# A change to a kernel

A Trainium2 kernel in Tile for eight cores. Each change is traced through the code before it is run; then its result is given, and at the end why.

## The inputs

From the reference program:

~~~python
D_MODEL = 1024
BATCH = 1
SEQ = 256
DEPTH = 1
ATT_HEADS = 8
ATT_HEAD_DIM = D_MODEL // ATT_HEADS
ATT_WIDTH = ATT_HEADS * ATT_HEAD_DIM
MOBA_BLOCK = 256
MOBA_TOPK = 3
Q_CHUNK = 16
REL_BUCKETS = 32
REL_MAX_DIST = 128
ML_HEADS = 4
ML_HEAD_DIM = D_MODEL // ML_HEADS
ML_WIDTH = ML_HEADS * ML_HEAD_DIM
ML_CHUNK = 64
CONV_WIDTH = 4
EPS = 1e-6
NEG_INF = -1e30
SPLIT = [ATT_WIDTH] * 4 + [ML_WIDTH] * 5 + [ML_HEADS, ML_HEADS] + [D_MODEL, D_MODEL]
D_IN = sum(SPLIT)
SPLIT_IDX = tuple(int(i) for i in np.cumsum(SPLIT)[:-1])
kernel_name = 'moba_mlstm_gated_hybrid'
_drawn_inputs = setup_float32
def setup_float32(seed: int = 0) -> dict:
    key = jax.random.key(0)
    ks = jax.random.split(key, 18)
    f32 = jnp.float32
    def nrm(k, shape, s):
        return jax.random.normal(k, shape, f32) * s
    D = D_MODEL
    return {
        'x': nrm(ks[0], (BATCH, SEQ, D), 1.0),
        'c': nrm(ks[1], (BATCH, D), 1.0),
        'w_ada': nrm(ks[2], (DEPTH, D, 3 * D), 0.5 * D ** -0.5),
        'b_ada': nrm(ks[3], (DEPTH, 3 * D), 0.02),
        'norm_w': 1.0 + nrm(ks[4], (DEPTH, D), 0.02),
        'w_in': nrm(ks[5], (DEPTH, D, D_IN), D ** -0.5),
        'q_norm_w': 1.0 + nrm(ks[6], (DEPTH, ATT_HEAD_DIM), 0.02),
        'k_norm_w': 1.0 + nrm(ks[7], (DEPTH, ATT_HEAD_DIM), 0.02),
        'rel_bias': nrm(ks[8], (REL_BUCKETS, ATT_HEADS), 0.5),
        'conv_w': nrm(ks[9], (DEPTH, CONV_WIDTH, 2 * ML_WIDTH), CONV_WIDTH ** -0.5),
        'conv_b': nrm(ks[10], (DEPTH, 2 * ML_WIDTH), 0.02),
        'b_igate': nrm(ks[11], (DEPTH, ML_HEADS), 0.1),
        'b_fgate': jnp.linspace(3.0, 6.0, ML_HEADS, dtype=f32)[None, :] + nrm(ks[12], (DEPTH, ML_HEADS), 0.1),
        'ml_norm_w': 1.0 + nrm(ks[13], (DEPTH, ML_WIDTH), 0.02),
        'w_att_proj': nrm(ks[14], (DEPTH, ATT_WIDTH, D), ATT_WIDTH ** -0.5),
        'w_ml_proj': nrm(ks[15], (DEPTH, ML_WIDTH, D), ML_WIDTH ** -0.5),
        'w_out': nrm(ks[16], (DEPTH, D, D), D ** -0.5),
    }
def setup_float32(seed=0):
    import zlib
    import numpy as np
    out = dict(_drawn_inputs(seed))
    spreads = {}
    factors = {'b_ada': 3.751,
     'norm_w': 8.0,
     'q_norm_w': 8.0,
     'k_norm_w': 8.0,
     'rel_bias': 2.821,
     'conv_b': 8.0,
     'b_igate': 8.0,
     'ml_norm_w': 8.0}
    for name, (base, spread) in spreads.items():
        noise = np.random.default_rng([zlib.crc32(name.encode()), seed]).standard_normal(out[name].shape)
        drawn = base * np.exp(spread * noise) if base else spread * noise
        out[name] = __import__('jax').numpy.asarray(drawn.astype(out[name].dtype))
    for name, factor in factors.items():
        out[name] = (out[name] * factor).astype(out[name].dtype)
    return out
def setup_inputs():
    return {k: jnp.asarray(v).astype(jnp.bfloat16) for k, v in setup_float32(0).items()}
~~~

## The kernel

This version passes the check below.

~~~python
import numpy as np
from concourse import bass, mybir
BF = mybir.dt.bfloat16
F32 = mybir.dt.float32
ALU = mybir.AluOpType
ACTF = mybir.ActivationFunctionType
AX = mybir.AxisListType
ALL8 = ("core_a", "core_b", "hbm")
PAIR = ("core_a", "core_b")
BIG = 1e30
EPS = 1e-6
def input_shard_spec():
    return {
        "c": (None, ALL8),
        "w_ada": (None, ALL8, None),
        "w_att_proj": (None, None, ALL8),
        "w_ml_proj": (None, None, ALL8),
        "w_out": (None, None, ALL8),
        "rel_bias": (None, PAIR),
        "ml_norm_w": (None, PAIR),
    }
def _bucket(n):
    nf = np.maximum(n, 1).astype(np.float32)
    large = 16 + (np.log(nf / np.float32(16)) / np.float32(np.log(8.0)) * np.float32(16)).astype(np.int32)
    return np.where(n < 16, n, np.minimum(large, 31))
def _onehot():
    d = 255 - np.arange(512)
    oh = np.zeros((33, 512), np.float32)
    b = _bucket(np.maximum(d, 0))
    for m in range(512):
        if d[m] >= 0:
            oh[b[m], m] = -1.0
        else:
            oh[32, m] = 1.0
    return oh
def kernel(tc, ins, outs):
    nc = tc.nc
    with (
        tc.sbuf_pool(name="c", bufs=1) as cp,
        tc.sbuf_pool(name="w", bufs=1) as wp,
        tc.psum_pool(name="ps", bufs=1) as pp,
    ):
        ada_all = cp.tile([128, 8, 16], F32, name="ada_all")
        adg_all = cp.tile([128, 8, 8], F32, name="adg_all")
        gat = [cp.tile([128, 8, 2, 128], BF, name=f"gat{t}") for t in range(2)]
        ygat = [cp.tile([128, 8, 128], BF, name=f"ygat{t}") for t in range(2)]
        ofin = [cp.tile([128, 8, 128], BF, name=f"ofin{t}") for t in range(2)]
        tick = cp.tile([128, 8, 1], F32, name="tick")
        shared = [ada_all[:], adg_all[:], tick[:]] + [a[:] for g in (gat, ygat, ofin) for a in g]
        with tc.collective(replica_groups=[list(range(8))], shared_outs=shared, sems=9) as cc:
            with tc.manual_schedule():
                _body(tc, nc, ins, outs[0][0], cp, wp, pp, cc, ada_all, adg_all, gat, ygat, ofin, tick)
def _body(tc, nc, ins, out, cp, wp, pp, cc, ada_all, adg_all, gat, ygat, ofin, tick):
    import ml_dtypes
    V, S, P, T = nc.vector, nc.scalar, nc.gpsimd, nc.tensor
    x = ins["x"][0]
    w_in = ins["w_in"][0].rearrange("(k p) n -> p k n", p=128)
    oh_c = nc.inline_tensor(_onehot().astype(ml_dtypes.bfloat16), "oh_c")
    sems = cc.sems
    def sb(shape, dt, name):
        return cp.tile(shape, dt, name=name)
    def pf(name, b):
        return pp.tile([128, 512], F32, name=name, tag=f"b{b}")
    def ph(name, b):
        return pf(name, b)[:, 0:256]
    def bcast(dst, src, sem, pat):
        return cc.remote_dma_broadcast_einops(dst, src, remote_sem=sem, repeat=pat)
    ccol = sb([128, 1], BF, "ccol")
    wada = wp.tile([128, 3072], BF, name="wada")
    rows = sb([32, 128], BF, "rows")
    rows2 = sb([16, 128], BF, "rows2")
    rows3 = sb([8, 128], BF, "rows3")
    xt = sb([128, 2, 1024], BF, "xt")
    xv = x.rearrange("(t p) d -> p t d", p=128)
    sy = nc.sync
    sy.dma_start(out=wada[:, 0:2048], in_=ins["w_ada"][0][:, 0:2048])
    sy.dma_start(out=ccol[:], in_=ins["c"].rearrange("o (p q) -> p (o q)", q=1))
    sy.dma_start(out=rows[8:32, :], in_=ins["b_ada"].rearrange("o (k p) -> (o k) p", p=128))
    sy.dma_start(out=rows[0:8, :], in_=ins["norm_w"].rearrange("o (k p) -> (o k) p", p=128))
    sy.dma_start(out=xt[:, 0, :], in_=xv[:, 0, :])
    sy.dma_start(out=xt[:, 1, :], in_=xv[:, 1, :])
    zer = sb([128, 256], BF, "zer")
    V.memset(zer[:], 0.0)
    big1 = sb([128, 1], F32, "big1")
    V.memset(big1[:], 3e38)
    actw = sb([128, 1], F32, "actw")
    S.activation(out=actw[:], in_=big1[:], func=ACTF.Exp, scale=-1.0)
    pid = nc.partition_id()
    par = pid % 2
    j = pid // 2
    base = j * 256 + (1 - par) * 4096
    cw = ins["conv_w"][0].rearrange("t (s n) -> (t s) n", s=2)
    for c in range(2):
        sy.dma_start(out=rows2[8 * c : 8 + 8 * c, :], in_=cw[:, bass.ds(j * 256 + c * 128, 128)])
    wif = wp.tile([128, 8, 8], BF, name="wif")
    gb = sb([1, 8], BF, "gb")
    sy.dma_start(out=gb[:, 0:4], in_=ins["b_igate"][:, :])
    sy.dma_start(out=gb[:, 4:8], in_=ins["b_fgate"][:, :])
    ones = sb([128, 256], BF, "ones")
    V.memset(ones[:], 1.0)
    onesf = sb([128, 128], F32, "onesf")
    V.memset(onesf[:], 1.0)
    rel = sb([33, 2], BF, "rel")
    V.memset(rel[:], BIG)
    ub = sb([128, 4, 259], BF, "ub")
    V.memset(ub[:, :, 0:3], 0.0)
    vs = sb([128, 2, 257], BF, "vs")
    V.memset(vs[:, :, 256:257], 1.0)
    rsc = sb([1, 256], F32, "rsc")
    V.memset(rsc[:], 0.0)
    def asel(out_, in_, cmp_, fill, base_, step):
        P.affine_select(out=out_, in_=in_, pattern=[[step, 128]], compare_op=cmp_, fill=fill, base=base_, channel_multiplier=-step if base_ == 0 else 1)
    ohs = sb([33, 512], BF, "ohs")
    P.dma_start(out=ohs[:], in_=oh_c[:, :])
    P.dma_start(out=rel[0:32, :], in_=ins["rel_bias"][:, :])
    ident = sb([128, 128], BF, "ident")
    asel(ident[:], zer[:, 0:128], ALU.not_equal, 1.0, 0, -1)
    mhalf = sb([128, 8], F32, "mhalf")
    P.memset(mhalf[:], -0.5)
    ident32 = sb([128, 128], BF, "ident32")
    asel(ident32[:], zer[:, 0:128], ALU.not_equal, 32.0, 0, -1)
    P.dma_start(out=rows3[2:3, :], in_=ins["q_norm_w"][:, :])
    P.dma_start(out=rows3[3:4, :], in_=ins["k_norm_w"][:, :])
    P.dma_start(out=rows3[0:2, :], in_=ins["ml_norm_w"].rearrange("o (k p) -> (o k) p", p=128))
    identf = sb([128, 128], F32, "identf")
    V.tensor_copy(identf[:], ident[:])
    def warm(n, h):
        pw = ph(f"pw{nc.next_id()}", h)
        for _ in range(n):
            T.matmul(pw[:], lhsT=zer[:, 0:128], rhs=zer[:], start=True, stop=True)
    warm(11, 7)
    pcols = ph("pcols", 0)
    pada = ph("pada", 1)
    T.matmul(pcols[:, 0:32], lhsT=rows[:], rhs=ident[0:32, 0:32], start=True, stop=True)
    cols = sb([128, 32], F32, "cols")
    V.tensor_copy(cols[:], pcols[:, 0:32])
    for m in range(16):
        T.matmul(pada[:, m : m + 1], lhsT=wada[:, m * 128 : (m + 1) * 128], rhs=ccol[:], start=True, stop=True)
    ada_mine = sb([128, 16], F32, "ada_mine")
    am = V.scalar_tensor_tensor(out=ada_mine[:], in0=cols[:, 8:24], scalar=0.125, in1=pada[:, 0:16], op0=ALU.mult, op1=ALU.add)
    inc = bcast(ada_all[:], ada_mine[:], sems[0], "R p f -> S p R f")
    ss = sb([128, 2], F32, "ss")
    rst = sb([128, 2], F32, "rst")
    dg = sb([128, 2, 128], BF, "dg")
    sq = sb([128, 2, 1024], BF, "sq")
    cols2 = sb([128, 16], F32, "cols2")
    warm(8, 7)
    pe_ = pf("pe_", 3)
    T.matmul(pe_[0:2, :], lhsT=rel[:], rhs=ohs[:], start=True, stop=True)
    pcols2 = ph("pcols2", 2)
    T.matmul(pcols2[:, 0:16], lhsT=rows2[:], rhs=ident[0:16, 0:16], start=True, stop=True)
    warm(10, 7)
    ss2 = sb([128, 2, 2], F32, "ss2")
    for t in range(2):
        S.activation(out=sq[:, t, 0:512], in_=xt[:, t, 0:512], func=ACTF.Square, accum_out=ss2[:, t, 0:1])
        xh = xt[:, t, 512:1024]
        V.tensor_tensor_reduce(out=sq[:, t, 512:1024], in0=xh, in1=xh, scale=1.0, scalar=1024 * EPS, op0=ALU.mult, op1=ALU.add, accum_out=ss2[:, t, 1:2])
        V.tensor_add(ss[:, t : t + 1], ss2[:, t, 0:1], ss2[:, t, 1:2])
        P.tensor_tensor(out=rst[:, t : t + 1], in0=ss[:, t : t + 1], in1=mhalf[:, 0:1], op=ALU.pow)
    V.tensor_copy(cols2[:], pcols2[:, 0:16])
    ers = sb([2, 512], BF, "ers")
    S.copy(out=ers[:], in_=pe_[0:2, :])
    hank = sb([128, 2, 256], BF, "hank")
    wt = {}
    def load(name, cols_, n):
        w = wp.tile([128, 8, n], BF, name=name)
        d = sy.dma_start(out=w[:], in_=cols_)
        wt[name] = w
        return d
    first = load("w0", w_in[:, :, bass.ds(base, 256)], 256)
    tc.add_manual_dep(
        first.ins, am.ins.name, mybir.DependencyInfo(mybir.DependencyClass.Sync, mybir.DependencyReason.DATA), reason="exchange first"
    )
    sy.dma_start(out=wif[:], in_=w_in[:, :, 9216:9224])
    load("w1", w_in[:, :, bass.ds(base + 1024, 256)], 256)
    cbv = ins["conv_b"].rearrange("o (s n) -> o s n", s=2)
    for i in range(2):
        sy.dma_start(out=rows3[4 + 2 * i : 6 + 2 * i, :], in_=cbv[:, i, bass.ds(j * 256, 256)].rearrange("o (c p) -> (o c) p", p=128))
    for h in range(2):
        e_ = ers[h : h + 1, :]
        sy.dma_start(out=hank[:, h, :], in_=bass.AP(tensor=e_.tensor, offset=e_.offset, ap=[list(e_.ap[0]), [1, 128], [1, 256]]))
    load("w4", w_in[:, :, bass.ds(base + 4096, 256)], 256)
    load("w2", w_in[:, :, bass.ds(base + 2048, 256)], 256)
    sy.dma_start(out=wada[:, 2048:3072], in_=ins["w_ada"][0][:, 2048:3072])
    load("w3", w_in[:, :, bass.ds(base + 3072, 256)], 256)
    load("wga", w_in[:, :, bass.ds(pid * 128 + 9224, 128)], 128)
    load("wgm", w_in[:, :, bass.ds(pid * 128 + 10248, 128)], 128)
    load("watt", ins["w_att_proj"][0].rearrange("(k p) n -> p k n", p=128), 128)
    load("wml", ins["w_ml_proj"][0].rearrange("(k p) n -> p k n", p=128), 128)
    load("wout", ins["w_out"][0].rearrange("(k p) n -> p k n", p=128), 128)
    cdiag = sb([128, 16, 128], BF, "cdiag")
    def diag(e, i):
        if e is S:
            S.activation(out=cdiag[:, i, :], in_=ident[:], func=ACTF.Copy, scale=cols2[:, i : i + 1])
        else:
            e.tensor_scalar(out=cdiag[:, i, :], in0=ident[:], scalar1=cols2[:, i : i + 1], scalar2=None, op0=ALU.mult)
    cc.wait_inc(sems[0], inc, acquire=[ada_all[:]])
    ada = sb([128, 24], F32, "ada")
    V.tensor_reduce(out=ada[:, 0:16], in_=ada_all[:].rearrange("p r c -> p c r"), axis=AX.X, op=ALU.add)
    acol = sb([128, 8], F32, "acol")
    V.scalar_tensor_tensor(out=acol[:], in0=ada[:, 8:16], scalar=1.0, in1=cols[:, 0:8], op0=ALU.add, op1=ALU.mult)
    for i in range(4):
        diag(S, 2 * i)
    for t in range(2):
        V.tensor_scalar(out=dg[:, t, :], in0=ident32[:], scalar1=rst[:, t : t + 1], scalar2=None, op0=ALU.mult)
    diag(V, 8)
    diag(V, 10)
    diag(V, 12)
    hT = sb([128, 8, 256], BF, "hT")
    for k2 in range(4):
        px = pf(f"px{k2}", (4, 5, 6, 0)[k2])
        for kk in range(2):
            k = 2 * k2 + kk
            for t in range(2):
                T.matmul(px[:, kk * 256 + t * 128 : kk * 256 + (t + 1) * 128], lhsT=xt[:, t, k * 128 : (k + 1) * 128], rhs=dg[:, t, :], start=True, stop=True)
        for kk in range(2):
            k = 2 * k2 + kk
            src = px[:, kk * 256 : (kk + 1) * 256]
            if k2 % 2 == 0:
                V.tensor_scalar(out=hT[:, k, :], in0=src, scalar1=acol[:, k : k + 1], scalar2=ada[:, k : k + 1], op0=ALU.mult, op1=ALU.add)
            else:
                S.activation(out=hT[:, k, :], in_=src, func=ACTF.Identity, scale=acol[:, k : k + 1], bias=ada[:, k : k + 1])
    KO = (0, 2, 1, 3, 4, 6, 5, 7)
    tri = sb([128, 128], BF, "tri")
    asel(tri[:], zer[:, 0:128], ALU.is_ge, BIG, 0, 1)
    anti = sb([128, 128], BF, "anti")
    asel(anti[:], zer[:, 0:128], ALU.not_equal, 1.0, -127, 1)
    trib = sb([128, 128], BF, "trib")
    asel(trib[:], ones[:, 0:128], ALU.is_ge, 0.0, 0, 1)
    mine = [sb([128, 2, 128], BF, f"mine{t}") for t in range(2)]
    z2 = sb([128, 2, 256], BF, "z2")
    thz = sb([128, 2, 256], BF, "thz")
    cols3 = sb([128, 8], F32, "cols3")
    def proj_T(p_, w, c0):
        for k in range(8):
            T.matmul(p_, lhsT=w[:, k, c0 : c0 + 128], rhs=hT[:, k, :], start=(k == 0), stop=(k == 7))
    def proj_n(p_, w, t):
        for k in range(8):
            T.matmul(p_, lhsT=hT[:, k, t * 128 : (t + 1) * 128], rhs=w[:, k, :], start=(k == 0), stop=(k == 7))
    def silu2_z(pz, c):
        S.activation(out=thz[:, c, :], in_=pz[:], func=ACTF.Tanh, scale=0.5)
        V.scalar_tensor_tensor(out=z2[:, c, :], in0=thz[:, c, :], scalar=1.0, in1=pz[:], op0=ALU.add, op1=ALU.mult)
    def get_cols3(h):
        p3 = ph(f"p3{nc.next_id()}", h)
        T.matmul(p3[:, 0:8], lhsT=rows3[:], rhs=ident[0:8, 0:8], start=True, stop=True)
        V.tensor_copy(cols3[:], p3[:, 0:8])
    gsel = sb([128, 1], F32, "gsel")
    gdg = sb([128, 128], BF, "gdg")
    gbc = sb([128, 128], BF, "gbc")
    wog = wp.tile([128, 8, 128], BF, name="wog")
    hcb = sb([128, 4], F32, "hcb")
    adg_mine = sb([128, 8], F32, "adg_mine")
    def ada_gate(b):
        padg = ph(f"padg{b}", b)
        for m in range(8):
            T.matmul(padg[:, m : m + 1], lhsT=wada[:, (16 + m) * 128 : (17 + m) * 128], rhs=ccol[:], start=True, stop=True)
        V.scalar_tensor_tensor(out=adg_mine[:], in0=cols[:, 24:32], scalar=0.125, in1=padg[:, 0:8], op0=ALU.mult, op1=ALU.add)
        return bcast(adg_all[:], adg_mine[:], sems[1], "R p f -> S p R f")
    thg = sb([128, 2, 256], BF, "thg")
    sg = sb([128, 2, 256], BF, "sg")
    def gates_y(b0, b1):
        pg = [ph(f"pg0{b0}", b0), ph(f"pg1{b1}", b1)]
        proj_T(pg[0][:], wt["wga"], 0)
        proj_T(pg[1][:], wt["wgm"], 0)
        for g in range(2):
            S.activation(out=thg[:, g, :], in_=pg[g][:], func=ACTF.Tanh, scale=0.5)
            V.tensor_scalar(out=sg[:, g, :], in0=thg[:, g, :], scalar1=0.5, scalar2=0.5, op0=ALU.mult, op1=ALU.add)
    def gate_prep(b):
        V.tensor_reduce(out=ada[:, 16:24], in_=adg_all[:].rearrange("p r c -> p c r"), axis=AX.X, op=ALU.add)
        V.tensor_copy(gsel[:], ada[:, bass.ds(pid + 16, 1)])
        V.tensor_scalar(out=gdg[:], in0=ident[:], scalar1=gsel[:, 0:1], scalar2=None, op0=ALU.mult)
        pgt = ph(f"pgt{nc.next_id()}", b)
        T.matmul(pgt[:, 0:128], lhsT=ones[:, 0:128], rhs=gdg[:], start=True, stop=True)
        S.copy(out=gbc[:], in_=pgt[:, 0:128])
    def gate_w(k0, k1):
        for k in range(k0, k1):
            V.tensor_mul(wog[:, k, :], wt["wout"][:, k, :], gbc[:])
    def send(t):
        return bcast(gat[t][:], mine[t][:], sems[2 + t], "R p c t -> S p R c t")
    with tc.If(par < 1, preferred_fallthrough_block=False) as cmp:
        pq = [ph("pq0", 2), ph("pq1", 3)]
        pk = [ph("pk0", 4), ph("pk1", 5)]
        pif = [ph("pif0", 7), ph("pif1", 1)]
        def gates_if(k, last):
            for t in range(2):
                T.matmul(pif[t][:, 0:8], lhsT=hT[:, k, t * 128 : (t + 1) * 128], rhs=wif[:, k, :], start=False, stop=last)
        for n, k in enumerate(KO):
            for c in range(2):
                T.matmul(pq[c][:], lhsT=wt["w0"][:, k, c * 128 : (c + 1) * 128], rhs=hT[:, k, :], start=(n == 0), stop=(n == 7))
            if n == 3:
                for t in range(2):
                    T.matmul(pif[t][:, 0:8], lhsT=ones[0:1, 0:128], rhs=gb[:], start=True, stop=False)
            if n >= 3:
                gates_if(KO[n - 3], False)
        for n in range(5, 8):
            gates_if(KO[n], n == 7)
        for i in range(8):
            diag(P, 2 * i + 1)
        diag(V, 14)
        def evac(sI, c):
            V.tensor_copy(ub[:, 2 * sI + c, 3:259], (pq, pk)[sI][c][:])
        gs = sb([128, 2, 2], F32, "gs")
        for t in range(2):
            V.tensor_copy(gs[:, t, :].rearrange("p (g o) -> p g o", o=1), pif[t][:, 0:8].rearrange("p (g h) -> p g h", g=2)[:, :, bass.ds(j, 1)])
        fv = gs[:, :, 1]
        ab = sb([128, 2], F32, "ab")
        V.scalar_tensor_tensor(out=ab[:], in0=fv, scalar=-1.0, in1=fv, op0=ALU.mult, op1=ALU.max)
        evac(0, 0)
        evac(0, 1)
        ex = sb([128, 2], F32, "ex")
        S.activation(out=ex[:], in_=ab[:], func=ACTF.Exp, scale=-1.0)
        ln = sb([128, 2], F32, "ln")
        S.activation(out=ln[:], in_=ex[:], func=ACTF.Ln, bias=1.0)
        actw2 = sb([128, 1], F32, "actw2")
        S.activation(out=actw2[:], in_=zer[:, 0:1], func=ACTF.Silu)
        proj_T(pk[0][:], wt["w1"], 0)
        evac(1, 0)
        get_cols3(1)
        proj_T(pk[1][:], wt["w1"], 128)
        evac(1, 1)
        lf = sb([128, 2], F32, "lf")
        lp = sb([128, 2, 2], BF, "lp")
        V.scalar_tensor_tensor(out=lf[:], in0=fv, scalar=0.0, in1=ln[:], op0=ALU.min, op1=ALU.subtract)
        V.tensor_copy(lp[:, :, 0], lf[:])
        V.tensor_sub(lp[:, :, 1], lf[:], lp[:, :, 0])
        mlw = sb([128, 2], F32, "mlw")
        V.tensor_scalar(out=mlw[:], in0=cols3[:, 0:2], scalar1=float(8.0 / np.sqrt(1024 * EPS)), scalar2=None, op0=ALU.mult)
        pc = [[ph("pcq0", 6), ph("pcq1", 0)], [ph("pck0", 2), ph("pck1", 3)]]
        def conv(sI, c):
            pcc = pc[sI][c][:]
            for tap in range(4):
                T.matmul(pcc, lhsT=cdiag[:, 8 * c + 2 * tap + sI, :], rhs=ub[:, 2 * sI + c, tap : tap + 256], start=(tap == 0), stop=(tap == 3))
        qk = sb([128, 2, 2, 256], BF, "qk")
        def act(sI, c):
            i = 2 * sI + c
            S.activation(out=qk[:, sI, c, :], in_=pc[sI][c][:], func=ACTF.Silu, bias=cols3[:, 4 + i : 5 + i])
        conv(0, 0)
        act(0, 0)
        conv(0, 1)
        act(0, 1)
        conv(1, 0)
        act(1, 0)
        pF = ph("pF", 7)
        T.matmul(pF[:, 0:2], lhsT=trib[:], rhs=lp[:, 0, :], start=True, stop=True)
        T.matmul(pF[:, 2:4], lhsT=trib[:], rhs=lp[:, 1, :], start=True, stop=False)
        T.matmul(pF[:, 2:4], lhsT=ones[:, 0:128], rhs=lp[:, 0, :], start=False, stop=True)
        Fc = sb([128, 2], F32, "Fc")
        V.tensor_reduce(out=Fc[:], in_=pF[:, 0:4].rearrange("p (t i) -> p t i", i=2), axis=AX.X, op=ALU.add)
        gg = sb([128, 2], F32, "gg")
        gh = sb([128, 2], BF, "gh")
        V.tensor_sub(gh[:], gs[:, :, 0], Fc[:])
        V.tensor_sub(gg[:], gs[:, :, 0], Fc[:])
        conv(1, 1)
        act(1, 1)
        S.activation(out=actw2[:], in_=zer[:, 0:1], func=ACTF.Exp)
        prow = ph("prow", 1)
        for t in range(2):
            T.matmul(prow[0:1, t * 128 : (t + 1) * 128], lhsT=gh[:, t : t + 1], rhs=ident[:], start=True, stop=True)
        Mr = sb([1, 256], BF, "Mr")
        V.tensor_tensor_scan(out=Mr[:], data0=prow[0:1, :], data1=rsc[:], initial=0.0, op0=ALU.max, op1=ALU.max)
        gcol = sb([128, 2], F32, "gcol")
        V.tensor_scalar(out=gcol[:], in0=gg[:], scalar1=float(-np.log(16.0)), scalar2=None, op0=ALU.add)
        pv = [ph("pv0", 5), ph("pv1", 3)]
        po = [ph("po0", 0), ph("po1", 2)]
        proj_n(pv[0][:], wt["w2"], 0)
        S.copy(out=vs[:, 0, 0:256], in_=pv[0][:])
        incg = ada_gate(3)
        pM = pf("pM", 4)
        one1 = ones[0:1, 0:128]
        T.matmul(pM[:, 0:128], lhsT=one1, rhs=Mr[:, 0:128], start=True, stop=False)
        T.matmul(pM[:, 0:128], lhsT=ident[:], rhs=tri[:], start=False, stop=True)
        T.matmul(pM[:, 128:256], lhsT=one1, rhs=Mr[:, 128:256], start=True, stop=True)
        T.matmul(pM[:, 256:384], lhsT=one1, rhs=Mr[:, 128:256], start=True, stop=False)
        T.matmul(pM[:, 256:384], lhsT=ident[:], rhs=tri[:], start=False, stop=True)
        for t in range(2):
            T.matmul(pF[:, 4 + t : 5 + t], lhsT=Mr[:, t * 128 : (t + 1) * 128], rhs=ones[0:1, 0:1], start=True, stop=True)
        pS = pf("pS", 6)
        for c in range(2):
            T.matmul(pS[:, 0:256], lhsT=qk[:, 1, c, 0:128], rhs=qk[:, 0, c, :], start=(c == 0), stop=(c == 1))
        for c in range(2):
            T.matmul(pS[:, 256:384], lhsT=qk[:, 1, c, 128:256], rhs=qk[:, 0, c, 128:256], start=(c == 0), stop=(c == 1))
        dmat = sb([128, 384], F32, "dmat")
        S.activation(out=dmat[:, 0:256], in_=pM[:, 0:256], func=ACTF.Exp, scale=-1.0, bias=gcol[:, 0:1])
        S.activation(out=dmat[:, 256:384], in_=pM[:, 256:384], func=ACTF.Exp, scale=-1.0, bias=gcol[:, 1:2])
        fm = sb([128, 2], F32, "fm")
        V.tensor_add(fm[:], Fc[:], pF[:, 4:6])
        V.tensor_scalar(out=fm[:], in0=fm[:], scalar1=-2.0, scalar2=None, op0=ALU.mult)
        flo = sb([128, 2], F32, "flo")
        pn = [pf("pn0", 1), pf("pn1", 5)]
        sT = sb([128, 384], BF, "sT")
        tho = sb([128, 2, 256], BF, "tho")
        u = sb([128, 2, 256], BF, "u")
        usq = sb([128, 2, 256], BF, "usq")
        d_ = sb([128, 4], F32, "d_")
        ssu = sb([128, 2], F32, "ssu")
        rr = sb([128, 2], F32, "rr")
        dgu = sb([128, 2, 128], BF, "dgu")
        S.activation(out=flo[:], in_=fm[:], func=ACTF.Exp)
        V.tensor_mul(sT[:], pS[:, 0:384], dmat[:])
        proj_n(po[0][:], wt["w4"], 0)
        S.activation(out=tho[:, 0, :], in_=po[0][:], func=ACTF.Tanh, scale=0.5)
        T.matmul(pn[0][:, 0:257], lhsT=sT[:, 0:128], rhs=vs[:, 0, :], start=True, stop=True)
        proj_n(pv[1][:], wt["w2"], 1)
        def utail(t):
            den = pn[t][:, 256:257]
            V.scalar_tensor_tensor(out=u[:, t, :], in0=tho[:, t, :], scalar=1.0, in1=pn[t][:, 0:256], op0=ALU.add, op1=ALU.mult)
            V.tensor_scalar(out=d_[:, 2 + t : 3 + t], in0=den, scalar1=den, scalar2=flo[:, t : t + 1], op0=ALU.mult, op1=ALU.max)
            V.tensor_tensor_reduce(out=usq[:, t, :], in0=u[:, t, :], in1=u[:, t, :], scale=float(1.0 / (1024 * EPS)), scalar=d_[:, 2 + t : 3 + t], op0=ALU.mult, op1=ALU.add, accum_out=ssu[:, t : t + 1])
            P.tensor_tensor(out=rr[:, t : t + 1], in0=ssu[:, t : t + 1], in1=mhalf[:, 0:1], op=ALU.pow)
        utail(0)
        S.copy(out=vs[:, 1, 0:256], in_=pv[1][:])
        proj_n(po[1][:], wt["w4"], 1)
        S.activation(out=tho[:, 1, :], in_=po[1][:], func=ACTF.Tanh, scale=0.5)
        T.matmul(pn[1][:, 0:257], lhsT=sT[:, 128:256], rhs=vs[:, 0, :], start=True, stop=False)
        T.matmul(pn[1][:, 0:257], lhsT=sT[:, 256:384], rhs=vs[:, 1, :], start=False, stop=True)
        pz = [ph("pz0", 6), ph("pz1", 4)]
        pu = [ph("pu0", 0), ph("pu1", 3)]
        def upart(t):
            V.tensor_scalar(out=dgu[:, t, :], in0=ident[:], scalar1=rr[:, t : t + 1], scalar2=None, op0=ALU.mult)
            for c in range(2):
                T.matmul(pu[t][:, c * 128 : (c + 1) * 128], lhsT=u[:, t, c * 128 : (c + 1) * 128], rhs=dgu[:, t, :], start=True, stop=True)
        def uout(t):
            for c in range(2):
                V.scalar_tensor_tensor(out=mine[t][:, c, :], in0=pu[t][:, c * 128 : (c + 1) * 128], scalar=mlw[:, c : c + 1], in1=z2[:, c, t * 128 : (t + 1) * 128], op0=ALU.mult, op1=ALU.mult)
        upart(0)
        utail(1)
        proj_T(pz[0][:], wt["w3"], 0)
        silu2_z(pz[0], 0)
        proj_T(pz[1][:], wt["w3"], 128)
        upart(1)
        silu2_z(pz[1], 1)
        uout(0)
        uout(1)
        inc_g = [send(t) for t in range(2)]
        gates_y(2, 7)
    with cmp.Else():
        wqk = sb([128, 1], F32, "wqk")
        pq = [ph("bq0", 2), ph("bq1", 3)]
        pk = [ph("bk0", 4), ph("bk1", 5)]
        pr = ph("pr", 7)
        prk = [ph("prk0", 1), ph("prk1", 2)]
        khl = sb([128, 2, 2, 256], BF, "khl")
        qhl = sb([128, 2, 2, 256], BF, "qhl")
        ksq = sb([128, 2, 256], BF, "ksq")
        qsq = sb([128, 2, 256], BF, "qsq")
        nrm = sb([128, 8], F32, "nrm")
        rn = sb([128, 8], F32, "rn")
        rkb = sb([128, 2, 256], F32, "rkb")
        rkd = sb([128, 4, 128], F32, "rkd")
        bias = sb([128, 2, 256], F32, "bias")
        for n, k in enumerate(KO):
            for h in range(2):
                T.matmul(pq[h][:], lhsT=wt["w0"][:, k, h * 128 : (h + 1) * 128], rhs=hT[:, k, :], start=(n == 0), stop=(n == 7))
        def split_q(h):
            S.copy(out=qhl[:, 0, h, :], in_=pq[h][:])
            S.activation(out=qsq[:, h, :], in_=pq[h][:], func=ACTF.Square)
            V.tensor_sub(qhl[:, 1, h, :], pq[h][:], qhl[:, 0, h, :])
        def split_k(h):
            S.activation(out=khl[:, 0, h, :], in_=pk[h][:], func=ACTF.Copy, scale=wqk[:, 0:1])
            S.activation(out=ksq[:, h, :], in_=pk[h][:], func=ACTF.Square)
            V.scalar_tensor_tensor(out=khl[:, 1, h, :], in0=pk[h][:], scalar=wqk[:, 0:1], in1=khl[:, 0, h, :], op0=ALU.mult, op1=ALU.subtract)
        def sums(a, h, o):
            for i in range(2):
                T.matmul(pr[:, o + 2 * h + i : o + 2 * h + i + 1], lhsT=a[:, h, i * 128 : i * 128 + 128], rhs=ones[:, 0:1], start=True, stop=True)
        def rnorm(a, b):
            V.tensor_scalar(out=nrm[:, a:b], in0=pr[:, a:b], scalar1=128 * EPS, scalar2=None, op0=ALU.add)
            P.tensor_tensor(out=rn[:, a:b], in0=nrm[:, a:b], in1=mhalf[:, 0 : b - a], op=ALU.pow)
        def rkdg(h):
            for i in range(2):
                V.tensor_scalar(out=rkd[:, 2 * h + i, :], in0=identf[:], scalar1=rn[:, 4 + 2 * h + i : 5 + 2 * h + i], scalar2=None, op0=ALU.mult)
        def rkbc(h):
            for i in range(2):
                T.matmul(prk[h][:, i * 128 : (i + 1) * 128], lhsT=onesf[:], rhs=rkd[:, 2 * h + i, :], start=True, stop=True)
            S.copy(out=rkb[:, h, :], in_=prk[h][:])
        pLs = [pf("pL0", 6), pf("pL1", 0)]
        def scores(h):
            pL = pLs[h]
            terms = ((0, 0), (0, 1), (1, 0))
            for n, (a, b) in enumerate(terms):
                T.matmul(pL[:, 0:128], lhsT=qhl[:, a, h, 0:128], rhs=khl[:, b, h, 0:128], start=(n == 0), stop=(n == 2))
            for n, (a, b) in enumerate(terms):
                T.matmul(pL[:, 128:384], lhsT=qhl[:, a, h, 128:256], rhs=khl[:, b, h, :], start=(n == 0), stop=(n == 2))
        lg = sb([128, 2, 384], F32, "lg")
        lb = sb([128, 2, 384], F32, "lb")
        mn = sb([128, 4], F32, "mn")
        sm = sb([128, 4], F32, "sm")
        pr_ = sb([128, 2, 384], BF, "pr_")
        dgs = sb([128, 4, 128], BF, "dgs")
        pts = sb([128, 2, 384], BF, "pts")
        def soft(h):
            for t, (a, b, c0) in enumerate(((0, 128, 128), (128, 384, 0))):
                i = 2 * h + t
                V.scalar_tensor_tensor(out=lg[:, h, a:b], in0=pLs[h][:, a:b], scalar=rn[:, 2 * h + t : 2 * h + t + 1], in1=rkb[:, h, 0 : b - a], op0=ALU.mult, op1=ALU.mult)
                V.tensor_tensor_reduce(out=lb[:, h, a:b], in0=lg[:, h, a:b], in1=bias[:, h, c0:256], scale=1.0, scalar=big1[:, 0:1], op0=ALU.add, op1=ALU.min, accum_out=mn[:, i : i + 1])
                S.activation(out=pr_[:, h, a:b], in_=lb[:, h, a:b], func=ACTF.Exp, scale=-1.0, bias=mn[:, i : i + 1], accum_out=sm[:, i : i + 1])
        def soft2(h, pT):
            V.reciprocal(sm[:, 2 * h : 2 * h + 2], sm[:, 2 * h : 2 * h + 2])
            for t in range(2):
                V.tensor_scalar(out=dgs[:, 2 * h + t, :], in0=ident[:], scalar1=sm[:, 2 * h + t : 2 * h + t + 1], scalar2=None, op0=ALU.mult)
            for i in range(3):
                T.matmul(pT[:, i * 128 : (i + 1) * 128], lhsT=pr_[:, h, i * 128 : (i + 1) * 128], rhs=dgs[:, 2 * h + (i + 1) // 2, :], start=True, stop=True)
            S.copy(out=pts[:, h, :], in_=pT[:, 0:384])
        get_cols3(0)
        V.tensor_scalar(out=wqk[:], in0=cols3[:, 2:3], scalar1=cols3[:, 3:4], scalar2=float(-np.sqrt(128.0)), op0=ALU.mult, op1=ALU.mult)
        split_q(0)
        split_q(1)
        proj_T(pk[0][:], wt["w1"], 0)
        sums(qsq, 0, 0)
        sums(qsq, 1, 0)
        rnorm(0, 4)
        split_k(0)
        proj_T(pk[1][:], wt["w1"], 128)
        sums(ksq, 0, 4)
        rnorm(4, 6)
        scores(0)
        split_k(1)
        pb = pf("pb", 0)
        for h in range(2):
            T.matmul(pb[:, h * 256 : (h + 1) * 256], lhsT=anti[:], rhs=hank[:, h, :], start=True, stop=True)
        S.copy(out=bias[:].rearrange("p h n -> p (h n)"), in_=pb[:])
        sums(ksq, 1, 4)
        rnorm(6, 8)
        rkdg(0)
        rkbc(0)
        scores(1)
        rkdg(1)
        rkbc(1)
        pv = [ph("bv0", 3), ph("bv1", 4)]
        proj_n(pv[0][:], wt["w2"], 0)
        soft(0)
        S.copy(out=vs[:, 0, 0:256], in_=pv[0][:])
        proj_n(pv[1][:], wt["w2"], 1)
        soft(1)
        incg = ada_gate(3)
        S.copy(out=vs[:, 1, 0:256], in_=pv[1][:])
        pz = [ph("bz0", 5), ph("bz1", 6)]
        proj_T(pz[0][:], wt["w3"], 0)
        soft2(0, pf("pT0", 1))
        silu2_z(pz[0], 0)
        soft2(1, pf("pT1", 2))
        proj_T(pz[1][:], wt["w3"], 128)
        silu2_z(pz[1], 1)
        pO = [ph("pO0", 3), ph("pO1", 0)]
        for h in range(2):
            T.matmul(pO[h][:], lhsT=vs[:, 0, h * 128 : (h + 1) * 128], rhs=pts[:, h, 0:256], start=True, stop=False)
            T.matmul(pO[h][:, 128:256], lhsT=vs[:, 1, h * 128 : (h + 1) * 128], rhs=pts[:, h, 256:384], start=False, stop=True)
        for t in range(2):
            for h in range(2):
                ts = slice(t * 128, (t + 1) * 128)
                V.scalar_tensor_tensor(out=mine[t][:, h, :], in0=pO[h][:, ts], scalar=0.5, in1=z2[:, h, ts], op0=ALU.mult, op1=ALU.mult)
        inc_g = [send(t) for t in range(2)]
        gates_y(4, 7)
    inc_t = bcast(tick[:], big1[:], sems[8], "R p f -> S p R f")
    cc.wait_inc(sems[1], incg, acquire=[adg_all[:]])
    gate_prep(5)
    xs = sb([128, 2, 128], BF, "xs")
    V.tensor_copy(xs[:], xt[:, :, bass.ds(pid * 128, 128)])
    gate_w(0, 8)
    ya = sb([128, 2, 2, 128], F32, "ya")
    ym = [sb([128, 128], BF, f"ym{t}") for t in range(2)]
    inc_y = []
    for t in range(2):
        cc.wait_inc(sems[2 + t], inc_g[t], acquire=[gat[t][:]])
        py = ph(f"py{t}", (6, 1)[t])
        for g, (o, w) in enumerate(((1, wt["watt"]), (0, wt["wml"]))):
            for k in range(8):
                T.matmul(py[:, g * 128 : (g + 1) * 128], lhsT=w[:, k, :], rhs=gat[t][:, 2 * (k // 2) + o, k % 2, :], start=(k == 0), stop=(k == 7))
        V.tensor_mul(ya[:, t], py[:].rearrange("p (g n) -> p g n", g=2), sg[:, :, t * 128 : (t + 1) * 128])
        V.tensor_add(ym[t][:], ya[:, t, 0, :], ya[:, t, 1, :])
        inc_y.append(bcast(ygat[t][:], ym[t][:], sems[4 + t], "R p t -> S p R t"))
    om = [sb([128, 128], BF, f"om{t}") for t in range(2)]
    inc_o = []
    warm(8, 7)
    for t in range(2):
        cc.wait_inc(sems[4 + t], inc_y[t], acquire=[ygat[t][:]])
        pout = ph(f"pout{t}", (3, 4)[t])
        for k in range(8):
            T.matmul(pout[:, 0:128], lhsT=ygat[t][:, k, :], rhs=wog[:, k, :], start=(k == 0), stop=(k == 7))
        V.tensor_add(om[t][:], pout[:, 0:128], xs[:, t, :])
        inc_o.append(bcast(ofin[t][:], om[t][:], sems[6 + t], "R p f -> S p R f"))
    cc.wait_inc(sems[8], inc_t, acquire=[tick[:]])
    ov = out.rearrange("(t p) d -> p t d", p=128)
    for t in range(2):
        cc.wait_inc(sems[6 + t], inc_o[t], acquire=[ofin[t][:]])
        e = sy if t == 0 else S
        e.dma_start(out=ov[:, t, :], in_=ofin[t][:].rearrange("p r f -> p (r f)"))
~~~

## The check

Each version is built for the chip and then run in the instruction-level simulator with its race detector on. The run must end, and the outputs must be finite and agree with the reference within bounds. A version can fail by a data race, a semaphore race, a deadlock, NaN or inf, wrong values, a read of memory that it has not written, or a refusal by the build. The simulator fills memory that was never written with NaN and refuses most reads of bytes that still belong to an earlier tile. Tile gives a tile its slot at its first write; tiles of one tag take their slots in the order in which the code first writes them, while other ready work may be reordered; a deadlock over slots is found when the kernel is built.

## Change 1, to the kernel above

~~~diff
--- before.py
+++ after.py
@@ -1,5 +1,6 @@
 import numpy as np
 from concourse import bass, mybir
+from concourse.libnrt import ArmIdentity
 BF = mybir.dt.bfloat16
 F32 = mybir.dt.float32
 ALU = mybir.AluOpType
@@ -46,11 +47,12 @@
         ygat = [cp.tile([128, 8, 128], BF, name=f"ygat{t}") for t in range(2)]
         ofin = [cp.tile([128, 8, 128], BF, name=f"ofin{t}") for t in range(2)]
         tick = cp.tile([128, 8, 1], F32, name="tick")
-        shared = [ada_all[:], adg_all[:], tick[:]] + [a[:] for g in (gat, ygat, ofin) for a in g]
-        with tc.collective(replica_groups=[list(range(8))], shared_outs=shared, sems=9) as cc:
+        tho = cp.tile([128, 2, 256], BF, name="tho")
+        shared = [ada_all[:], adg_all[:], tick[:], tho[:]] + [a[:] for g in (gat, ygat, ofin) for a in g]
+        with tc.collective(replica_groups=[list(range(8))], shared_outs=shared, sems=10) as cc:
             with tc.manual_schedule():
-                _body(tc, nc, ins, outs[0][0], cp, wp, pp, cc, ada_all, adg_all, gat, ygat, ofin, tick)
-def _body(tc, nc, ins, out, cp, wp, pp, cc, ada_all, adg_all, gat, ygat, ofin, tick):
+                _body(tc, nc, ins, outs[0][0], cp, wp, pp, cc, ada_all, adg_all, gat, ygat, ofin, tick, tho)
+def _body(tc, nc, ins, out, cp, wp, pp, cc, ada_all, adg_all, gat, ygat, ofin, tick, tho):
     import ml_dtypes
     V, S, P, T = nc.vector, nc.scalar, nc.gpsimd, nc.tensor
     x = ins["x"][0]
@@ -163,7 +165,7 @@
     hank = sb([128, 2, 256], BF, "hank")
     wt = {}
     def load(name, cols_, n):
-        w = wp.tile([128, 8, n], BF, name=name)
+        w = wt[name] if name in wt else wp.tile([128, 8, n], BF, name=name)
         d = sy.dma_start(out=w[:], in_=cols_)
         wt[name] = w
         return d
@@ -179,15 +181,10 @@
     for h in range(2):
         e_ = ers[h : h + 1, :]
         sy.dma_start(out=hank[:, h, :], in_=bass.AP(tensor=e_.tensor, offset=e_.offset, ap=[list(e_.ap[0]), [1, 128], [1, 256]]))
-    load("w4", w_in[:, :, bass.ds(base + 4096, 256)], 256)
+    load("w4", w_in[:, :, bass.ds(j * 256 + 8192, 256)], 256)
     load("w2", w_in[:, :, bass.ds(base + 2048, 256)], 256)
     sy.dma_start(out=wada[:, 2048:3072], in_=ins["w_ada"][0][:, 2048:3072])
     load("w3", w_in[:, :, bass.ds(base + 3072, 256)], 256)
-    load("wga", w_in[:, :, bass.ds(pid * 128 + 9224, 128)], 128)
-    load("wgm", w_in[:, :, bass.ds(pid * 128 + 10248, 128)], 128)
-    load("watt", ins["w_att_proj"][0].rearrange("(k p) n -> p k n", p=128), 128)
-    load("wml", ins["w_ml_proj"][0].rearrange("(k p) n -> p k n", p=128), 128)
-    load("wout", ins["w_out"][0].rearrange("(k p) n -> p k n", p=128), 128)
     cdiag = sb([128, 16, 128], BF, "cdiag")
     def diag(e, i):
         if e is S:
@@ -275,6 +272,38 @@
     def gate_w(k0, k1):
         for k in range(k0, k1):
             V.tensor_mul(wog[:, k, :], wt["wout"][:, k, :], gbc[:])
+    for name in ("wga", "wgm", "watt", "wml", "wout"):
+        wt[name] = wp.tile([128, 8, 128], BF, name=name)
+    def late_load(name, after=None):
+        d = late[name]()
+        if after is not None:
+            tc.add_manual_dep(
+                d.ins, after.ins.name, mybir.DependencyInfo(mybir.DependencyClass.Sync, mybir.DependencyReason.DATA), reason="exchange first"
+            )
+    late = {
+        "wga": lambda: load("wga", w_in[:, :, bass.ds(pid * 128 + 9224, 128)], 128),
+        "wgm": lambda: load("wgm", w_in[:, :, bass.ds(pid * 128 + 10248, 128)], 128),
+        "watt": lambda: load("watt", ins["w_att_proj"][0].rearrange("(k p) n -> p k n", p=128), 128),
+        "wml": lambda: load("wml", ins["w_ml_proj"][0].rearrange("(k p) n -> p k n", p=128), 128),
+        "wout": lambda: load("wout", ins["w_out"][0].rearrange("(k p) n -> p k n", p=128), 128),
+    }
+    tho_b = sb([128, 2, 256], BF, "tho_b")
+    phys = {}
+    for k in range(128):
+        a = ArmIdentity(k, n=128)
+        phys[a.logical] = a.pa
+    def send_o():
+        for arm in tc.SwitchCoreId(engines=[mybir.EngineType.Pool], n=128):
+            q = phys[arm.logical ^ 1]
+            cc.remote_dma_fused(
+                [
+                    bass.RemoteDMATransfer(
+                        dma_engine_mask=0xFFFF,
+                        srcs=[tho_b[:]],
+                        dsts=[bass.Dst(tho[:], rid=q.rid, pnc=q.pnc, write_sem=sems[9].sem)],
+                    )
+                ]
+            )
     def send(t):
         return bcast(gat[t][:], mine[t][:], sems[2 + t], "R p c t -> S p R c t")
     with tc.If(par < 1, preferred_fallthrough_block=False) as cmp:
@@ -297,6 +326,8 @@
         for i in range(8):
             diag(P, 2 * i + 1)
         diag(V, 14)
+        for name in ("wga", "wgm", "watt", "wml", "wout"):
+            late_load(name)
         def evac(sI, c):
             V.tensor_copy(ub[:, 2 * sI + c, 3:259], (pq, pk)[sI][c][:])
         gs = sb([128, 2, 2], F32, "gs")
@@ -324,7 +355,7 @@
         V.tensor_copy(lp[:, :, 0], lf[:])
         V.tensor_sub(lp[:, :, 1], lf[:], lp[:, :, 0])
         mlw = sb([128, 2], F32, "mlw")
-        V.tensor_scalar(out=mlw[:], in0=cols3[:, 0:2], scalar1=float(8.0 / np.sqrt(1024 * EPS)), scalar2=None, op0=ALU.mult)
+        V.tensor_scalar(out=mlw[:], in0=cols3[:, 0:2], scalar1=float(16.0 / np.sqrt(1024 * EPS)), scalar2=None, op0=ALU.mult)
         pc = [[ph("pcq0", 6), ph("pcq1", 0)], [ph("pck0", 2), ph("pck1", 3)]]
         def conv(sI, c):
             pcc = pc[sI][c][:]
@@ -361,7 +392,6 @@
         gcol = sb([128, 2], F32, "gcol")
         V.tensor_scalar(out=gcol[:], in0=gg[:], scalar1=float(-np.log(16.0)), scalar2=None, op0=ALU.add)
         pv = [ph("pv0", 5), ph("pv1", 3)]
-        po = [ph("po0", 0), ph("po1", 2)]
         proj_n(pv[0][:], wt["w2"], 0)
         S.copy(out=vs[:, 0, 0:256], in_=pv[0][:])
         incg = ada_gate(3)
@@ -388,7 +418,6 @@
         flo = sb([128, 2], F32, "flo")
         pn = [pf("pn0", 1), pf("pn1", 5)]
         sT = sb([128, 384], BF, "sT")
-        tho = sb([128, 2, 256], BF, "tho")
         u = sb([128, 2, 256], BF, "u")
         usq = sb([128, 2, 256], BF, "usq")
         d_ = sb([128, 4], F32, "d_")
@@ -397,24 +426,25 @@
         dgu = sb([128, 2, 128], BF, "dgu")
         S.activation(out=flo[:], in_=fm[:], func=ACTF.Exp)
         V.tensor_mul(sT[:], pS[:, 0:384], dmat[:])
-        proj_n(po[0][:], wt["w4"], 0)
-        S.activation(out=tho[:, 0, :], in_=po[0][:], func=ACTF.Tanh, scale=0.5)
-        T.matmul(pn[0][:, 0:257], lhsT=sT[:, 0:128], rhs=vs[:, 0, :], start=True, stop=True)
+        S.activation(out=actw2[:], in_=zer[:, 0:1], func=ACTF.Silu)
         proj_n(pv[1][:], wt["w2"], 1)
+        S.copy(out=vs[:, 1, 0:256], in_=pv[1][:])
+        cc.wait_inc(sems[9], 16, acquire=[tho[:]])
         def utail(t):
             den = pn[t][:, 256:257]
             V.scalar_tensor_tensor(out=u[:, t, :], in0=tho[:, t, :], scalar=1.0, in1=pn[t][:, 0:256], op0=ALU.add, op1=ALU.mult)
             V.tensor_scalar(out=d_[:, 2 + t : 3 + t], in0=den, scalar1=den, scalar2=flo[:, t : t + 1], op0=ALU.mult, op1=ALU.max)
             V.tensor_tensor_reduce(out=usq[:, t, :], in0=u[:, t, :], in1=u[:, t, :], scale=float(1.0 / (1024 * EPS)), scalar=d_[:, 2 + t : 3 + t], op0=ALU.mult, op1=ALU.add, accum_out=ssu[:, t : t + 1])
             P.tensor_tensor(out=rr[:, t : t + 1], in0=ssu[:, t : t + 1], in1=mhalf[:, 0:1], op=ALU.pow)
-        utail(0)
-        S.copy(out=vs[:, 1, 0:256], in_=pv[1][:])
-        proj_n(po[1][:], wt["w4"], 1)
-        S.activation(out=tho[:, 1, :], in_=po[1][:], func=ACTF.Tanh, scale=0.5)
+        T.matmul(pn[0][:, 0:257], lhsT=sT[:, 0:128], rhs=vs[:, 0, :], start=True, stop=True)
         T.matmul(pn[1][:, 0:257], lhsT=sT[:, 128:256], rhs=vs[:, 0, :], start=True, stop=False)
         T.matmul(pn[1][:, 0:257], lhsT=sT[:, 256:384], rhs=vs[:, 1, :], start=False, stop=True)
+        utail(0)
+        utail(1)
         pz = [ph("pz0", 6), ph("pz1", 4)]
         pu = [ph("pu0", 0), ph("pu1", 3)]
+        def zsilu(c):
+            S.activation(out=z2[:, c, :], in_=pz[c][:], func=ACTF.Silu)
         def upart(t):
             V.tensor_scalar(out=dgu[:, t, :], in0=ident[:], scalar1=rr[:, t : t + 1], scalar2=None, op0=ALU.mult)
             for c in range(2):
@@ -422,13 +452,12 @@
         def uout(t):
             for c in range(2):
                 V.scalar_tensor_tensor(out=mine[t][:, c, :], in0=pu[t][:, c * 128 : (c + 1) * 128], scalar=mlw[:, c : c + 1], in1=z2[:, c, t * 128 : (t + 1) * 128], op0=ALU.mult, op1=ALU.mult)
+        proj_T(pz[0][:], wt["w3"], 0)
+        zsilu(0)
+        proj_T(pz[1][:], wt["w3"], 128)
+        zsilu(1)
         upart(0)
-        utail(1)
-        proj_T(pz[0][:], wt["w3"], 0)
-        silu2_z(pz[0], 0)
-        proj_T(pz[1][:], wt["w3"], 128)
         upart(1)
-        silu2_z(pz[1], 1)
         uout(0)
         uout(1)
         inc_g = [send(t) for t in range(2)]
@@ -520,25 +549,34 @@
         S.copy(out=bias[:].rearrange("p h n -> p (h n)"), in_=pb[:])
         sums(ksq, 1, 4)
         rnorm(6, 8)
+        po = [ph("bo0", 3), ph("bo1", 5)]
+        def gate_o(t):
+            proj_n(po[t][:], wt["w4"], t)
+            return S.activation(out=tho_b[:, t, :], in_=po[t][:], func=ACTF.Tanh, scale=0.5)
+        gate_o(0)
         rkdg(0)
         rkbc(0)
         scores(1)
         rkdg(1)
         rkbc(1)
-        pv = [ph("bv0", 3), ph("bv1", 4)]
+        o_done = gate_o(1)
+        send_o()
+        for name in ("wga", "wgm", "watt", "wml"):
+            late_load(name, o_done)
+        pv = [ph("bv0", 4), ph("bv1", 3)]
         proj_n(pv[0][:], wt["w2"], 0)
         soft(0)
         S.copy(out=vs[:, 0, 0:256], in_=pv[0][:])
         proj_n(pv[1][:], wt["w2"], 1)
         soft(1)
-        incg = ada_gate(3)
+        incg = ada_gate(7)
         S.copy(out=vs[:, 1, 0:256], in_=pv[1][:])
         pz = [ph("bz0", 5), ph("bz1", 6)]
+        soft2(0, pf("pT0", 1))
         proj_T(pz[0][:], wt["w3"], 0)
-        soft2(0, pf("pT0", 1))
-        silu2_z(pz[0], 0)
         soft2(1, pf("pT1", 2))
         proj_T(pz[1][:], wt["w3"], 128)
+        silu2_z(pz[0], 0)
         silu2_z(pz[1], 1)
         pO = [ph("pO0", 3), ph("pO1", 0)]
         for h in range(2):
@@ -547,8 +585,9 @@
         for t in range(2):
             for h in range(2):
                 ts = slice(t * 128, (t + 1) * 128)
-                V.scalar_tensor_tensor(out=mine[t][:, h, :], in0=pO[h][:, ts], scalar=0.5, in1=z2[:, h, ts], op0=ALU.mult, op1=ALU.mult)
+                sent = V.scalar_tensor_tensor(out=mine[t][:, h, :], in0=pO[h][:, ts], scalar=0.5, in1=z2[:, h, ts], op0=ALU.mult, op1=ALU.mult)
         inc_g = [send(t) for t in range(2)]
+        late_load("wout", sent)
         gates_y(4, 7)
     inc_t = bcast(tick[:], big1[:], sems[8], "R p f -> S p R f")
     cc.wait_inc(sems[1], incg, acquire=[adg_all[:]])
~~~

### Trace

1. The hunks, in order.
 - Import: `ArmIdentity`.
 - `kernel`: `tho` becomes a [128,2,256] BF tile in `cp`, listed in `shared`. The semaphore count goes from 9 to 10.
 - `load`: reuses `wt[name]` if it is present.
 - `w4` is loaded from `j * 256 + 8192`. Five loads leave the common part.
 - New: tiles for those five, `late_load`, `tho_b`, `phys`, and `send_o` (remote DMA, `sems[9]`).
 - Even arm: five late loads; `mlw` factor 8 to 16; `po` (tags b0, b2) and local `tho` removed; a wait on `sems[9]` for 16; matmul order changed; `zsilu` replaces `silu2_z`.
 - Odd arm: `bo0` (b3), `bo1` (b5), `gate_o`, `send_o`, gated loads; `bv0`/`bv1` on b4/b3; `ada_gate(7)`; `soft2` moved; `late_load("wout", sent)`.

2. Which columns does `w4` hold? `base = j * 256 + (1 - par) * 4096`. With par = 0, the old `base + 4096` is j*256 + 8192, equal to the new offset. With par = 1 the old value was j*256 + 4096, and `w4` was not used. For pid 5, j = 2 and the offset is 8704; for pid 4 it is 8704 as well. The largest is j = 3: 8960 + 256 = 9216, where `wif` begins. Both cores of a pair now hold the output-gate weight of head j.

3. Does the odd core compute the same gate? `proj_n(po[t][:], wt["w4"], t)` reads `hT`, built on every core from the full `x` and the summed `ada`. The result is [128 rows, 256 columns], tanh with scale 0.5, in `tho_b[:, t, :]`. The removed even code wrote exactly this to `tho[:, t, :]`. Values match.

4. Is the destination right? `phys[a.logical] = a.pa` is filled for k = 0..127, and `q = phys[arm.logical ^ 1]`. Logical 1 sends to 0, 3 to 2, 7 to 6. Only odd cores reach `send_o`, in `cmp.Else()`. Each even core therefore has one writer. This takes the logical id to have the parity of `nc.partition_id()`; the printed lines do not define `ArmIdentity`.

5. Who writes `tho` before the read, and what does 16 mean? The one transfer has `dma_engine_mask=0xFFFF` and `write_sem=sems[9].sem`. By the Trainium skill's DMA page each participating engine's last descriptor is a strongly ordered +1, so only the full 16 means that all data landed. Sixteen engines give 16, and `cc.wait_inc(sems[9], 16, acquire=[tho[:]])` asks for 16. No other transfer uses `sems[9]`, so no other increment can fill the count. How a fused transfer counts internally is not printed; 16 is consistent with the mask. The only readers, in `utail(0)` and `utail(1)`, follow the wait.

6. Can the write arrive too early? `tho` has no local writer and no earlier tenant's reader in this code. An odd core reaches `gate_o` only after `hT`, which follows `cc.wait_inc(sems[0], inc, ...)`, which needs `ada_mine` from the even partner. The partner has therefore entered the collective before the transfer. On the source side, `send_o` reads `tho_b` after both ACT writes, and `tho_b` is never rewritten. No unordered pair remains.

7. Can the pair deadlock? The even core waits for the odd core's `send_o`. That needs `w4`, `hT`, ACT, and Pool work already issued (`rnorm(0,4)`, `rnorm(4,6)`, `rnorm(6,8)`). None of it waits for an even core beyond `sems[0]`. The even core's own `sems[1]` broadcast is issued by `ada_gate(3)` before its `sems[9]` wait. The odd core first waits on `sems[1]` after the If. There is no cycle, whichever engine carries the wait.

8. Even arm, banks.
 - b3: `pck1`, `padg3`, `pv1`, `pu1`. `pv1` is read by `S.copy(out=vs[:, 1, ...])`, now directly after its projection, so `pu1` can follow.
 - b0: `pcq1`, `pu0`; `act(0,1)` reads the former.
 - b2: `pck0`, then `pg0`; `act(1,0)` has read the former.
 - b1: `prow`, `pn0`, with `prow` read by the scan.
 - b5: `pv0`, `pn1`, with `pv0` copied.
 - b6: `pS` to `pz0`, after the `sT` multiply. b4: `pM` to `pz1`, after the two Exp reads.
 Each earlier tile's reader is ahead in code. Closed.

9. Even arm, order and values. `pn[1]` reads `vs[:, 1, :]`, whose columns 0:256 are copied before and whose column 256 comes from the memset. Its group is start=True then start=False into bank 5, with no other group between them. `z2` was (tanh(z/2)+1)·z = 2·silu(z); now it is silu(z), and `mlw` doubles from 8.0 to 16.0, so `uout` is unchanged. `upart` needs `rr` from `utail`, both earlier. The dummy Silu writes `actw2`, which is already allocated in this arm. Values hold.

10. Odd arm, banks.
 - b3: `bq1`, `bo0`, `bv1`, `pO0`. `split_q(1)` reads `bq1` before `gate_o(0)`; tanh reads `bo0`; the copy to `vs[:, 1]` reads `bv1` before `pO`.
 - b5: `bk1`, `bo1`, `bz0`. `split_k(1)` precedes `gate_o(1)`. `bz0` is read by `silu2_z`, now after `soft2(1)`.
 - b4: `bk0`, `bv0`, then `pg0` of `gates_y(4, 7)`. `split_k(0)` and the `vs[:, 0]` copy close them.
 - b7: `pr`, `padg7`, `pg1`. The last `pr` read is `rnorm(6, 8)`, long before.
 - b6: `pL0`, `bz1`; `soft(0)` reads `pL0`. b1 and b2: `prk0`/`prk1` are copied in `rkbc` before `pT0`/`pT1`.
 First-write order agrees with code order on each of these tags.

11. Does the reordered `soft2` meet a circular wait among in-order engines? TensorE runs `pv1`, `padg`, `pT0`, `pz0`, `pT1`, `pz1`. `pT0` needs `dgs` from VectorE, after `soft(0)` and `soft(1)`, which need scores, `rkb` and `bias`, all earlier. ACT copies `pts` for both heads, then takes tanh of `pz[0]` and `pz[1]`. Nothing points backwards.

12. The late loads. Both arms load all five names: the even arm in one loop, the odd arm four after `o_done` and `wout` after `sent`. So `gates_y`, `gate_w` and the `py` matmuls find written bytes on either path. Could the manual dependency stall SP for ever? `o_done` depends on `w4` and `hT`, and `w4` is issued in the common part; `sent` depends on `w3`, issued there too. `gates_y(4, 7)` needs only `wga`/`wgm`, gated on `o_done`. In `load`, `name in wt` is true for the five, so no second tile of the tag is made. How a DMA completion inside an arm is joined after the If is builder code not printed; the tracking is stated to be automatic.

13. Legality and space. ACT reads PSUM and writes BF SBUF in `gate_o` and `zsilu`; the remote transfer moves SBUF to SBUF, BF to BF, 1 KiB per partition on each side. `tho` was in SBUF already and `tho_b` adds 1 KiB per partition, so the growth is small. The dead `w4` load on even cores has no reader, which harms nothing.

14. Weighing. The riskiest new access is the peer's write into `tho`, closed by the sixteen increments of the 0xFFFF mask against `cc.wait_inc(sems[9], 16, acquire=[tho[:]])`, and by the `sems[0]` exchange for its earliest moment. Next is the nested `SwitchCoreId` with its 128 arms, which rests on code not shown. No printed line leads to a failure, so the forecast is that the version passes.

Verdict before the run: it passes the check (chance of passing: 75 in 100).

### Result

The version passed the check.

## Why change 1 passed

A near version read memory that it had not written, or went out of bounds:

~~~text
concourse.bass_interp.WorkerFailure: Worker process crashed during simulation: 3 (exit code 1), 7 (exit code 1)
Worker 3 raised RuntimeError: Attempt to read data for sbuf tensor wout_995 (id: 123) accessed memory that's potentially conflicting with
- wout_412 (line 168, id: 77)
(The other workers' errors are in this exception's `raised`, and on stderr.)
~~~

From that version to this one:

~~~diff
--- before.py
+++ after.py
@@ -166,5 +166,5 @@
     wt = {}
     def load(name, cols_, n):
-        w = wp.tile([128, 8, n], BF, name=name)
+        w = wt[name] if name in wt else wp.tile([128, 8, n], BF, name=name)
         d = sy.dma_start(out=w[:], in_=cols_)
         wt[name] = w
@@ -273,4 +273,6 @@
         for k in range(k0, k1):
             V.tensor_mul(wog[:, k, :], wt["wout"][:, k, :], gbc[:])
+    for name in ("wga", "wgm", "watt", "wml", "wout"):
+        wt[name] = wp.tile([128, 8, 128], BF, name=name)
     def late_load(name, after=None):
         d = late[name]()
~~~

The riskiest place is `wt` across the two arms. Both arms call `late_load` for all five names, but Python runs both while the kernel is built, so a name left in `wt` by the Else arm is what the code after the join reads.

This version allocates each weight once, before the If, with `wt[name] = wp.tile([128, 8, 128], BF, name=name)`. `load` then reuses it through `w = wt[name] if name in wt else ...`. Either arm's DMA therefore writes the tile that `gate_w` and the `py` matmuls read.

The near version made a new tile on every `load`. The Else arm's `wout` replaced the first arm's in `wt`. On a core that took the first arm, `gate_w` after the join would read the Else arm's tile, while the bytes were written as the first arm's. The message fits: a read of `wout_995` meets `wout_412`. The first is the Else arm's tile: `gate_w` is the only reader of `wout`, and by then `wt` holds what the second arm left. Bytes held by `wout_412` point to a core that took the first arm. The message does not say which arm workers 3 and 7 took; both numbers are odd, so this reading needs a worker's number to differ from the `pid` that picks the arm. `gate_w` is the first post-join reader of these weights, which agrees with `wout` being named before `watt` or `wml`.

The rule, that most reads may not touch bytes that still belong to an earlier tile, comes from the message and the stated check.

On a chip. No chip run of this version is shown, and a pass in the simulator leaves that open.

The trace in hindsight. The forecast was right, and step 12 decided it: one tile per late weight, filled in either arm. One phrase in step 7 is loose: "whichever engine carries the wait". By default `cc.wait_inc` executes nothing and holds no engine; this core's later accesses to `tho` wait for the count. The no-cycle finding stands.

Steps 4 and 5 rested on code not printed: the parity of `ArmIdentity` and how a fused transfer counts. The pass settles both for the simulator: the gate reached the right partner, and the announced 16 was met. Step 12 left the joining of arm-local DMAs to the builder; the pass settles that too. Step 12 did not spell out that the name would otherwise keep the Else arm's tile.

To carry over. When loads move into both arms of a Tile If and are read after the join, check that both arms write one tile allocated before the If, rather than a Python name the second arm rebinds.
